# A change to a kernel

A Trainium2 kernel in raw Bass. Each change is traced through the code before it is run; then its result is given, and at the end why.

## The inputs

From the reference program:

~~~python
D_MODEL = 1024
BATCH = 1
SEQ = 256
DEPTH = 1
D_MIX = D_MODEL
HEAD_DIM = 64
G_WIDTH = D_MIX // 4
R_WIDTH = 3 * D_MIX // 8
M_WIDTH = D_MIX - G_WIDTH - R_WIDTH
G_HEADS = G_WIDTH // HEAD_DIM
R_HEADS = R_WIDTH // HEAD_DIM
M_HEADS = M_WIDTH // HEAD_DIM
CHUNK = 128
W_LORA = 64
A_LORA = 64
G_LORA = 128
CONV_K = 3
G_PROJ = 2 * G_WIDTH
R_PROJ = 3 * R_WIDTH + W_LORA + A_LORA + G_LORA
M_PROJ = 4 * M_WIDTH + 4 * M_HEADS
P_IN = G_PROJ + R_PROJ + M_PROJ
N_EXPERTS = 32
TOP_K = 4
D_FF = D_MODEL
SWIGLU_LIMIT = 7.0
SWIGLU_ALPHA = 1.702
MOE_BLOCK = 256
LN_EPS = 1e-5
RWKV_GN_EPS = 64e-5
DEEPNORM_ALPHA = (2 * DEPTH) ** 0.25
DEEPNORM_BETA = (8 * DEPTH) ** -0.25
kernel_name = 'hybrid_gmlp_rwkv7_mlstm_moe_encoder'
~~~

The reference program's inputs, by name, type and shape:

~~~text
x: float32 [1, 256, 1024]
w_in: float32 [1, 1024, 3480]
gmlp_ln_g: float32 [1, 256]
gmlp_ln_b: float32 [1, 256]
gmlp_ws: float32 [1, 4, 128, 128]
gmlp_bs: float32 [1, 4, 128]
rwkv_mu: float32 [1, 2, 1408]
rwkv_w0: float32 [1, 2, 384]
rwkv_w2: float32 [1, 2, 64, 384]
rwkv_a0: float32 [1, 2, 384]
rwkv_a2: float32 [1, 2, 64, 384]
rwkv_g2: float32 [1, 128, 384]
rwkv_k_k: float32 [1, 384]
rwkv_k_a: float32 [1, 384]
rwkv_r_k: float32 [1, 6, 64]
rwkv_ln_g: float32 [1, 384]
rwkv_ln_b: float32 [1, 384]
mlstm_conv_w: float32 [1, 3, 768]
mlstm_conv_b: float32 [1, 768]
mlstm_gate_b: float32 [1, 24]
mlstm_ln_g: float32 [1, 384]
w_out: float32 [1, 1024, 1024]
ln1_g: float32 [1, 1024]
ln1_b: float32 [1, 1024]
router_w: float32 [1, 1024, 32]
router_b: float32 [1, 32]
exp_w1: float32 [1, 32, 1024, 2048]
exp_b1: float32 [1, 32, 2048]
exp_w2: float32 [1, 32, 1024, 1024]
exp_b2: float32 [1, 32, 1024]
ln2_g: float32 [1, 1024]
ln2_b: float32 [1, 1024]
~~~

## The kernel

This version passes the check below. Parts that the changes do not touch are left out, as marked.

~~~python
import numpy as np
import concourse.bass as bass
from concourse import mybir
from contextlib import ExitStack
P = 128
D = 1024
S = 256
KD = D // P
NCH = S // P
HD = 64
RH = 6
RW = RH * HD
NP = RH // 2
GW = 256
NE = 32
TOPK = 4
SLOTS = 64
AHEAD = 8
MAXPASS = S // SLOTS
F = 1024
R0 = 512
M0 = R0 + 3 * RW + 256
PIN = M0 + 4 * RW + 24
LEVELS = (2, 4, 8, 16, 32, 64)
KAPPA = float(np.exp(-0.5))
ALPHA = 2.0 ** 0.25
LN_EPS = 1e-5
GN_EPS = 64e-5
BIG = 1e30
C_ID, C_BONE = 0, 128
C_MASK2 = 256
C_GM = C_MASK2 + 512
C_X2 = C_GM + 2 * len(LEVELS) * P
C_HSEL = C_X2 + 2 * P
C_SELM = C_HSEL + 2
C_ONES = C_SELM + RH * P
C_IOTA = C_ONES + P
NCONST = C_IOTA + P
def constants():
# ... lines 40 to 44 left out
    for d in range(2):
        before = (row < col) if d == 0 else (row > col)
        c[:, C_MASK2 + 256 * d:C_MASK2 + 256 * d + P] = before
        c[:, C_MASK2 + 256 * d + P:C_MASK2 + 256 * d + 256] = before | (row == col)
        late, early = (row, col) if d == 0 else (col, row)
        for n, m in enumerate(LEVELS):
            off = (late // (2 * m) == early // (2 * m)) & (late // m % 2 == 1) & (early // m % 2 == 0)
            o = C_GM + (d * len(LEVELS) + n) * P
            c[:, o:o + P] = off | (row == col)
        late, early = early, late
# ... lines 55 to 62 left out
ROWS = {}
# ... lines 64 to 68 left out
NROWS = _n
T_TILES = ([("C", 0, "v", 2), ("C", 128, "wa", 0), ("C", 256, "gd", 0)]
# ... lines 71 to 73 left out
MU_COL = {"r": 0, "k": 3, "v": 6, "wa": 9, "gd": 10}
NR = 11
NT = len(T_TILES)
PIECES = {"C": (R0 + 1024, 384, 2), "A": (R0, 512, 3), "B": (R0 + 512, 512, 4), "D": (M0, 512, 5),
          "E": (M0 + 512, 256, 0), "F": (M0 + 768, 384, 1), "G": (M0 + 1152, 408, 0), "H": (0, 512, 1)}
FILLS = ((0, 2, 0), (0, 3, 1), (1, 2, 0), (1, 3, 1), (0, 0, 2), (0, 1, 0), (1, 0, 2), (1, 1, 0))
OUT_ORDER = ((0, 1), (5, 6), (7, 2), (3, 4))
TOK_TILES = [(p, c) for p in "FGH" for c in range(NCH)]
def encoder_kernel(nc, t, out, dbg=None):
    f32 = mybir.dt.float32
    i32 = mybir.dt.int32
    ALU = mybir.AluOpType
    ACT = mybir.ActivationFunctionType
    X = mybir.AxisListType.X
    ctx = ExitStack()
    with ctx:
        def sem(name):
            return ctx.enter_context(nc.semaphore(name))
        SLOT = 4096
        ring = ctx.enter_context(nc.sbuf_tensor("ring", [P, 6 * SLOT], f32))
        POOLN = 28620
        pool_t = ctx.enter_context(nc.sbuf_tensor("pool", [P, POOLN], f32))
        bank = [ctx.enter_context(nc.psum_tensor(f"bank{i}", [P, 512], f32)) for i in range(8)]
        npass_i = ctx.enter_context(nc.sbuf_tensor("npass_i", [P, 1], i32))
        top = [0]
        def carve(n):
            o = top[0]
            top[0] += n
            assert top[0] <= POOLN, top[0]
            return o
        def view(o, *shape):
            n = int(np.prod(shape))
            a = pool_t[:, o:o + n]
            names = "abcd"[:len(shape)]
            if len(shape) == 1:
                return a
            return a.rearrange(f"p ({' '.join(names)}) -> p {' '.join(names)}",
                               **{k: v for k, v in zip(names[1:], shape[1:])})
        def rview(slot, o, *shape):
            n = int(np.prod(shape))
            a = ring[:, slot * SLOT + o:slot * SLOT + o + n]
            names = "abcd"[:len(shape)]
            if len(shape) == 1:
                return a
            return a.rearrange(f"p ({' '.join(names)}) -> p {' '.join(names)}",
                               **{k: v for k, v in zip(names[1:], shape[1:])})
        def pview(b, o, *shape):
            n = int(np.prod(shape))
            a = bank[b][:, o:o + n]
            names = "abcd"[:len(shape)]
            if len(shape) == 1:
                return a
            return a.rearrange(f"p ({' '.join(names)}) -> p {' '.join(names)}",
                               **{k: v for k, v in zip(names[1:], shape[1:])})
        def spread(a, n):
            return a.unsqueeze(len(a.shape)).broadcast_to(list(a.shape) + [n])
        cst = view(carve(NCONST), NCONST)
        x_tok = view(carve(2048), NCH, D)
        o_xT = carve(2048)
        xT = view(o_xT, KD, S)
        o_grp = carve(2048)
        grp = view(o_grp, NCH, D)
        pcol = view(carve(NROWS), NROWS)
        o_s = carve(1536)
# ... lines 138 to 169 left out
        pbuf = view(carve(768), 2, 384)
        sq = rview(4, 3840, NCH * 2, HD)
        gcolm = view(carve(2 * NCH * RH), 2, NCH, RH)
        emt = view(carve(NCH * RH * 2), 2, NCH, RH)
        gam = view(carve(4), 2, 2)
        own = view(carve(11), 11)
        sref = view(carve(4), 2, NCH)
        den = view(carve(4), 2, NCH)
        rec = view(carve(4), 2, NCH)
        bsum = view(carve(NCH * RH), NCH, RH)
        mix_top = top[0]
        sgq = view(o_grp, 6, S)
        kkraw = rview(4, 0, NP, S)
        kksq = rview(4, 768, NP, S)
        orw = view(o_vT, NCH, 2, HD)
        hm = view(o_vT + 256, NCH, 2, HD)
        ntmp = view(o_vT + 512, 2, NCH, HD)
        row0 = view(o_xT, 2, S)
        row1 = view(o_xT + 512, 2, S)
        row2 = view(o_xT + 1024, 2, S)
        row3 = view(o_xT + 1536, 2, S)
        prow = view(o_grp, P)
        wsraw = view(o_grp + 128, 4, P)
        nqT = rview(2, 0, 2, 4, 256)
        mpT = rview(2, 2048, 2, 4, 256)
        xm = rview(3, 0, 2, 4, P)
        oT = rview(3, 3584, NCH, P)
        xmT = rview(3, 1024, 2, 4, P)
        gm = rview(3, 2048, 2, 4, P)
        bktok = rview(3, 3072, 2, 2, P)
        srel = rview(4, 0, 2, S)
        s_exc = rview(4, 512, 2, S)
        e_inc = rview(4, 1024, 2, S)
        gsq = rview(3, 3584, NCH, GW)
        e_inv = rview(4, 1536, 2, S)
        kdir = rview(4, 2048, 2, S)
        tmpk = rview(4, 2560, 2, S)
        rrk = rview(4, 3072, S)
        kka = rview(4, 3328, S)
        kds = rview(4, 3584, S)
        ar_ = [rview(5, 1024 * b, 2, NCH, 2, P) for b in range(2)]
        ktz = [rview(5, 2048 + 512 * h, 2, NCH, P) for h in range(2)]
        btz = [rview(5, 3072 + 512 * h, 2, NCH, P) for h in range(2)]
        wout = [rview(h, 0, KD, 512) for h in range(2)]
        ln4 = view(o_s, 4, D)
        top[0] = o_m
        rw = view(carve(KD * NE), KD, NE)
        rb = view(carve(NE), NE)
        lg = view(carve(NCH * NE), NCH, NE)
        mx = view(carve(NCH * 8), NCH, 8)
        mgt = view(carve(NCH * NE), NCH, NE)
        meq = view(carve(NCH * NE), NCH, NE)
        mcum = view(carve(NCH * NE), NCH, NE)
        msk = view(carve(NCH * NE), NCH, NE)
        gates = view(carve(NCH * NE), NCH, NE)
        al_id = view(carve(P), P)
        posm = view(carve(NCH * (NE * MAXPASS + 1)), NCH, NE * MAXPASS + 1)
        gatex = view(carve(NCH * (NE * MAXPASS + 1)), NCH, NE * MAXPASS + 1)
# ... lines 228 to 243 left out
        assert top[0] <= POOLN
        w1s = [rview(q, 0, 2, 2 * F) for q in range(4)]
        w2s = [rview(4 + h, 0, 4, D) for h in range(2)]
        assert top[0] + SLOT <= POOLN
        w1x = [view(o, 2, 2 * F) for o in (top[0], o_s, o_xT)]
        ident = cst[:, C_ID:C_ID + P]
        bones = cst[:, C_BONE:C_BONE + P]
        ones = cst[:, C_ONES:C_ONES + P]
        hsel = cst[:, C_HSEL:C_HSEL + 2]
        def mask2(d):
            return cst[:, C_MASK2 + 256 * d:C_MASK2 + 256 * d + 256]
        def tri(d, inclusive):
            o = C_MASK2 + 256 * d + P * inclusive
            return cst[:, o:o + P]
        def gmask(d, n):
            o = C_GM + (d * len(LEVELS) + n) * P
            return cst[:, o:o + P]
        def par(name, i):
            return pcol[:, ROWS[name] + i:ROWS[name] + i + 1]
        LNO = {"gg": (0, GW), "gb": (GW, GW), "rg": (2 * GW, RW), "rb": (2 * GW + RW, RW),
# ... lines 264 to 267 left out
        s_small = sem("small_weights_loaded")
# ... lines 269 to 291 left out
        s_bon = sem("bonus_products_ready")
        s_prod = sem("products_done")
        s_prev = sem("products_evacuated")
        s_gps = sem("x2T_ready")
# ... lines 296 to 299 left out
        s_xn = sem("level_update_done")
        s_bk = sem("bk_transposed")
        s_bkev = sem("bk_evacuated")
        s_w = sem("w_done")
        s_wev = sem("w_evacuated")
# ... lines 305 to 361 left out
        s_one = sem("ones_ready")
        s_qk = sem("qk_ready")
        s_gtr2 = sem("tokens_transposed")
        s_htr = sem("hidden_transposed")
# ... lines 366 to 391 left out
        def row_bc(a):
            return a.unsqueeze(0).broadcast_to([P, a.shape[0]])
        block = ctx.enter_context(nc.Block())
        NPAR = 11
        @block.sync
        def _(sp):
            def load_piece(p):
                c0, n, slot = PIECES[p]
                sp.dma_start(rview(slot, 0, KD, n), w_in[:, :, c0:c0 + n]).then_inc(s_piece[p], 16)
            sp.dma_start(x_tok, x_d).then_inc(s_x, 16)
            load_piece("C")
# ... lines 403 to 417 left out
            def load_slot(e, q, odd):
                if q < 4:
                    src = ew1[e][q]
                    if q < 3 and odd:
                        sp.dma_start(w1x[q], src).then_inc(s_slotx[q], 16)
                    else:
                        sp.dma_start(w1s[q], src).then_inc(s_slot[q], 16)
                else:
                    sp.dma_start(w2s[q - 4], ew2[e][q - 4]).then_inc(s_slot[q], 16)
            def first_parts(e, it, odd):
                for q in range(3):
                    sp.wait_ge(s_w1, it * 4 + (q - 7))
                    load_slot(e, q, odd)
            def last_parts(e, it):
                sp.wait_ge(s_w1, it * 4)
                load_slot(e, 3, False)
                for q in range(4, 6):
                    sp.wait_ge(s_w2, it * 2 + (q - 5))
                    load_slot(e, q, False)
            def from_second(it0):
                with sp.Fori(0, AHEAD // 2) as e2:
                    for odd in range(2):
                        e = e2 * 2 + odd
                        first_parts(e + 2, it0 + e + 2, odd)
                        last_parts(e + 1, it0 + e + 1)
                last_parts(AHEAD + 1, it0 + (AHEAD + 1))
                with sp.Fori(AHEAD // 2, NE // 2 - 1) as e2:
                    for odd in range(2):
                        e = e2 * 2 + odd
                        first_parts(e + 2, it0 + e + 2, odd)
                        last_parts(e + 2, it0 + e + 2)
# ... lines 449 to 451 left out
            sp.wait_ge(s_grp, 7)
            for i, name in enumerate(("ln1_g", "ln1_b")):
                sp.dma_start(ln4[:, i], row_bc(t[name][0])).then_inc(s_late, 16)
            sp.dma_start(rw, t["router_w"][0].rearrange("(k p) e -> p k e", p=P)).then_inc(s_late, 16)
# ... lines 456 to 477 left out
            sp.wait_ge(s_gts, npass * NE)
            for i, name in enumerate(("ln2_g", "ln2_b")):
                sp.dma_start(ln4[:, 2 + i], row_bc(t[name][0])).then_inc(s_late2, 16)
            for c in range(NCH):
# ... lines 482 to 485 left out
        def _(act):
            A = nc.scalar.activation
# ... lines 488 to 504 left out
            for g in range(4):
                act.wait_ge(s_xtr, g + 1)
                A(xT[:, 2 * g:2 * g + 2, :], pview(g, 0, 2, S), ACT.Copy).then_inc(s_xev, 1)
            def base_of(i):
                act.wait_ge(s_proj, i + 1)
                if i >= 2:
                    act.wait_ge(s_shift, i - 1)
                piece, col, kind, j = T_TILES[i]
                if i < NR:
                    if i == 0:
                        act.wait_ge(s_pev, 2)
                    m = MU_COL[kind] + (j if kind in "rkv" else 0)
                    A(base[:, i % 2], bank[i % 4][:, 0:S], ACT.Copy, scale=own[:, m:m + 1]).then_inc(s_base, 1)
                else:
                    A(base[:, i % 2], bank[i % 4][:, 0:S], ACT.Identity, bias=par("cb", j),
                      scale=par("cw", 6 + j)).then_inc(s_base, 1)
            def z_sigmoids(pt):
                act.wait_ge(s_z, pt + 1)
                b = 4 + 2 * (pt % 2)
                for d in range(2):
                    A(sigw[:, pt, d], bank[b][:, S * d:S * d + S], ACT.Sigmoid, bias=par("w0", 3 * d + pt))
                    last = A(icl[:, pt, d], bank[b + 1][:, S * d:S * d + S], ACT.Sigmoid,
                             bias=par("a0", 3 * d + pt))
                last.then_inc(s_sig, 1)
            for i in range(NR):
                base_of(i)
                if i == 3:
                    act.wait_ge(s_shift, 2)
                    A(wa[0:64], wa[0:64], ACT.Tanh).then_inc(s_lora, 1)
                if i == 4:
                    act.wait_ge(s_shift, 3)
                    A(gd, gd, ACT.Sigmoid).then_inc(s_lora, 1)
            z_sigmoids(0)
            z_sigmoids(1)
            base_of(11)
            base_of(12)
            z_sigmoids(2)
            base_of(13)
            base_of(14)
            act.wait_ge(s_kmx, 2)
            A(kk, kk, ACT.Sqrt).then_inc(s_kkd, 1)
            act.wait_ge(s_vtr, 1)
            A(vtok[:, 0], bank[4][:, 0:RW], ACT.Copy)
            A(vtok[:, 1], bank[5][:, 0:RW], ACT.Copy).then_inc(s_vev, 1)
            base_of(15)
            base_of(16)
            act.wait_ge(s_vtr, 2)
            A(gate_r[:, 0], bank[6][:, 0:RW], ACT.Copy)
            A(gate_r[:, 1], bank[7][:, 0:RW], ACT.Copy).then_inc(s_vev, 1)
            act.wait_ge(s_shift, NT)
            A(sgq, qk, ACT.Sigmoid).then_inc(s_silu, 1)
            for j in range(4):
# ... lines 557 to 559 left out
                if piece == "F":
                    A(mv[:, c, :, 0:HD], b[:, 0:RW].rearrange("p (h e) -> p h e", h=RH), ACT.Copy).then_inc(s_base, 1)
                else:
                    A(osig[:, c], b[:, 0:RW], ACT.Sigmoid)
                    A(gt[:, c], b[:, RW:RW + 24], ACT.Copy).then_inc(s_base, 1)
            def inv_root(which):
                roots[0] += 1
                act.wait_ge(s_var, roots[0])
                v = stat[which][1]
                A(v, v, ACT.Ln).then_inc(s_ach, 1)
                achain[0] += 1
                act.wait_ge(s_ach, achain[0])
                A(v, v, ACT.Exp, scale=-0.5).then_inc(s_std, 1)
            def key_scales(pt):
                if pt:
                    act.wait_ge(s_bon, pt)
                A(rrk, rT[:, pt], ACT.Copy, scale=par("rk", pt))
                A(kka, kT[:, pt], ACT.Copy, scale=par("ka", pt)).then_inc(s_ksc, 1)
            def decay_exps(pt):
                act.wait_ge(s_rel, pt + 1)
                A(e_inv, srel, ACT.Exp, scale=KAPPA)
                A(e_inc, srel, ACT.Exp, scale=-KAPPA)
                A(gam[:, pt % 2], gam[:, pt % 2], ACT.Exp, scale=-KAPPA)
                A(s_exc, s_exc, ACT.Exp, scale=-KAPPA).then_inc(s_exp, 1)
            act.wait_ge(s_kk2, 1)
            key_scales(0)
            decay_exps(0)
            for j in (4, 5):
                act.wait_ge(s_proj, NT + j + 1)
                A(gel[:, j - 4], bank[(NT + j) % 4][:, 0:512], ACT.Gelu).then_inc(s_base, 1)
            act.wait_ge(s_grow, 1)
            A(row1[0:6], row1[0:6], ACT.Exp, scale=-1.0).then_inc(s_ach, 1)
            act.wait_ge(s_ach, 1)
            A(row1[0:6], row1[0:6], ACT.Ln, bias=1.0).then_inc(s_gact, 1)
            def factors(h):
                act.wait_ge(s_arg, h + 1)
                A(ebuf, ebuf, ACT.Exp, scale=-1.0).then_inc(s_de, 1)
            for pt in range(NP):
                for d in range(2):
                    act.wait_ge(s_bk, 2 * pt + d + 1)
                    for h in range(2):
                        hc = slice(HD * h, HD * h + HD)
                        last = A(bktok[:, d, :, hc], pview(4 * d + 2, 0, 2, 2, P)[:, :, h, hc], ACT.Copy)
                    last.then_inc(s_bkev, 1)
                for d in range(2):
                    act.wait_ge(s_x2, 2 * pt + d + 1)
                    A(xm[:, d], pview(1 + 4 * d, 0, 4, P), ACT.Copy).then_inc(s_xup, 1)
                for n in range(len(LEVELS)):
                    for d in range(2):
                        act.wait_ge(s_xn, 12 * pt + 2 * n + d + 1)
                        if n < len(LEVELS) - 1:
                            A(xm[:, d], pview(1 + 4 * d, 0, 4, P), ACT.Copy)
                        A(xmT[:, d], pview(2 + 4 * d, 0, 4, P), ACT.Copy).then_inc(s_xup, 1)
                    if n == 0 and pt:
                        inv_root("r")
                    if n == 1:
                        if pt == 0:
                            act.wait_ge(s_gcol, 1)
                            A(emt, emt, ACT.Exp, scale=-1.0).then_inc(s_gcev, 1)
# ... lines 619 to 627 left out
                for step in range(2):
                    for d in range(2):
                        c = d if step == 0 else 1 - d
                        act.wait_ge(s_w, 4 * pt + 2 * step + d + 1)
                        A(wbuf[:, d, c::2], pview(4 * d + 1, 0, 2, HD), ACT.Copy).then_inc(s_wev, 1)
                    for d in range(2):
                        c = d if step == 0 else 1 - d
                        act.wait_ge(s_u, 4 * pt + 2 * step + d + 1)
                        A(ubuf[:, d, c::2], pview(4 * d + 2, 256, 4, HD)[:, c::2], ACT.Copy).then_inc(s_uev, 1)
                    if step == 0:
                        for d in range(2):
                            act.wait_ge(s_h, 2 * pt + d + 1)
                            for h in range(2):
                                hp = slice(HD * h, HD * h + HD)
                                last = A(hst[hp, d, hp], bank[4 * d][hp, 0:HD], ACT.Copy, scale=gam[hp, pt % 2, d:d + 1])
                            last.then_inc(s_hev, 1)
                        if pt == NP - 1:
                            inv_root("m")
                act.wait_ge(s_o, pt + 1)
                A(oT, pview(3, 0, NCH, P), ACT.Copy).then_inc(s_oTe, 1)
            for g in range(3):
                act.wait_ge(s_gT, g + 1)
                A(xT[:, 2 * g:2 * g + 2, :], pview(g, 0, 2, S), ACT.Copy).then_inc(s_gTe, 1)
            inv_root("r")
            act.wait_ge(s_gT, 4)
            A(xT[:, 6:8, :], pview(3, 0, 2, S), ACT.Copy).then_inc(s_gTe, 1)
            def wide_root(n):
                act.wait_ge(s_var2, n)
                v = mvar[:, (n - 1) % 2, 1:2]
                achain[0] += 1
                A(v, v, ACT.Ln).then_inc(s_ach, 1)
                act.wait_ge(s_ach, achain[0])
                A(v, v, ACT.Exp, scale=-0.5).then_inc(s_std2, 1)
            for c in range(NCH):
                wide_root(c + 1)
                for q in range(2):
                    act.wait_ge(s_x1t, 2 * c + q + 1)
                    A(xT[:, 4 * q:4 * q + 4, P * c:P * c + P], pview(2 * c + q, 0, 4, P), ACT.Copy).then_inc(s_x1e, 1)
            act.wait_ge(s_rexp_in, 1)
            for c in range(NCH):
                last = A(gates[:, c], lg[:, c], ACT.Exp, bias=small[:, c:c + 1])
            last.then_inc(s_rexp, 1)
            act.wait_ge(s_gath, 1)
            A(xsr, bank[7][:, :], ACT.Copy).then_inc(s_xsr, 1)
            act.wait_ge(s_gtr2, 1)
            A(xs, pview(7, 0, 4, P), ACT.Copy).then_inc(s_xs, 1)
            act.wait_ge(s_moe, 2)
            npass = act.value_load(npass_i[0:1, 0:1], min_val=1, max_val=MAXPASS)
            with act.Fori(0, npass) as p:
                with act.Fori(0, NE) as e:
                    it = p * NE + e
                    act.wait_ge(s_gts, it + 1)
                    A(gT, bank[6][:, 0:S], ACT.Copy).then_inc(s_gtev, 1)
                    act.wait_ge(s_hg, it + 1)
                    A(sg, hr, ACT.Sigmoid, scale=1.702).then_inc(s_hs, 1)
                    act.wait_ge(s_gath, it + 2)
                    A(xsr, bank[7][:, :], ACT.Copy).then_inc(s_xsr, 1)
                    act.wait_ge(s_htr, it + 1)
                    A(hT, pview(4, 0, 4, P), ACT.Copy).then_inc(s_htev, 1)
                    act.wait_ge(s_gtr2, it + 2)
                    A(xs, pview(7, 0, 4, P), ACT.Copy).then_inc(s_xs, 1)
                    act.wait_ge(s_w2, it * 2 + 2)
                    A(ysb, bank[6][:, :], ACT.Copy).then_inc(s_yev, 1)
            wide_root(3)
            wide_root(4)
        @block.tensor
        def _(pe):
            mm = nc.tensor.matmul
            tr = nc.tensor.transpose
            pe.wait_ge(s_cst, 16)
            pe.wait_ge(s_x, 16)
            for g in range(4):
                for k in range(2):
                    for c in range(NCH):
                        last = tr(pview(g, 0, 2, S)[:, k, P * c:P * c + P],
                                  x_tok[:, c, P * (2 * g + k):P * (2 * g + k + 1)], ident)
                last.then_inc(s_xtr, 1)
            pe.wait_ge(s_par, 16 * NPAR)
            tr(bank[4][:, 0:NROWS], prow[0:NROWS, :], ident[0:NROWS, 0:NROWS])
            for g in range(4):
                last = tr(bank[5][:, P * g:P * g + P], wsraw[:, g], ident)
            last.then_inc(s_ptr, 1)
            pe.wait_ge(s_xev, 4)
            loaded = []
            def piece_ready(p):
                if p not in loaded:
                    pe.wait_ge(s_piece[p], 16)
                    loaded.append(p)
            def bank_free(i):
                if i >= 4:
                    if i - 4 < NT:
                        pe.wait_ge(s_shift, i - 3)
                    else:
                        pe.wait_ge(s_base, i - 3)
            def t_tile(i):
                p, col, _, _ = T_TILES[i]
                piece_ready(p)
                bank_free(i)
                w = rview(PIECES[p][2], 0, KD, PIECES[p][1])
                for k in range(KD):
                    last = mm(bank[i % 4][:, 0:S], w[:, k, col:col + P], xT[:, k], start=(k == 0), stop=(k == KD - 1))
                last.then_inc(s_proj, 1)
            def tok_tile(j):
                p, c = TOK_TILES[j]
                piece_ready(p)
                bank_free(NT + j)
                n = PIECES[p][1]
                w = rview(PIECES[p][2], 0, KD, n)
                for k in range(KD):
                    last = mm(bank[(NT + j) % 4][:, 0:n], xT[:, k, P * c:P * c + P], w[:, k, :],
                              start=(k == 0), stop=(k == KD - 1))
                last.then_inc(s_proj, 1)
            def z_tiles(pt):
                b = 4 + 2 * (pt % 2)
                if pt == 2:
                    pe.wait_ge(s_sig, 1)
                for d in range(2):
                    mm(bank[b][:, S * d:S * d + S], lora2[0:64, d, P * pt:P * pt + P], wa[0:64], start=True, stop=True)
                for d in range(2):
                    last = mm(bank[b + 1][:, S * d:S * d + S], lora2[64:128, d, P * pt:P * pt + P], wa[64:128],
                              start=True, stop=True)
                last.then_inc(s_z, 1)
# ... lines 750 to 763 left out
            mm(bank[7][:, 0:S], bones, kf[:, 512:768], start=True, stop=True).then_inc(s_ss, 1)
            t_tile(13)
            t_tile(14)
            pe.wait_ge(s_sig, 3)
            for c in range(NCH):
                for pt in range(NP):
                    last = tr(bank[4 + c][:, P * pt:P * pt + P], vT[:, pt, P * c:P * c + P], ident)
            last.then_inc(s_vtr, 1)
            t_tile(15)
            t_tile(16)
            pe.wait_ge(s_kmx, 2)
            pe.wait_ge(s_lora, 2)
            for c in range(NCH):
                last = mm(bank[6 + c][:, 0:RW], gd[:, P * c:P * c + P], g2, start=True, stop=True)
            last.then_inc(s_vtr, 1)
            for j in range(6):
                tok_tile(j)
            pe.wait_ge(s_base, NT + 4)
            pe.wait_ge(s_vev, 1)
            for k in range(4):
                for c in range(NCH):
                    last = tr(bank[4 + k // 2][0:RH, S * (k % 2) + P * c:S * (k % 2) + P * c + P],
                              gt[:, c, RH * k:RH * k + RH], ident)
            last.then_inc(s_gtr, 1)
            def m_rows(h):
                if h:
                    pe.wait_ge(s_pt, h)
                for d in range(2):
                    last = mm(bank[3][:, S * d:S * d + S], cst[0:RH, C_SELM + P * h:C_SELM + P * h + P],
                              row1[0:RH, d], start=True, stop=True)
                last.then_inc(s_mb, 1)
            def scores(h):
                pe.wait_ge(s_arg, h + 1)
                hp = slice(HD * (h % 2), HD * (h % 2) + HD)
                for sc in range(NCH):
                    last = mm(bank[3][:, S * sc:S * sc + S], qk[hp, 3 + h // 2, P * sc:P * sc + P], qk[hp, h // 2],
                              start=True, stop=True)
                last.then_inc(s_sc, 1)
            def weigh(h):
                pe.wait_ge(s_pt, h + 1)
                pe.wait_ge(s_bev, h // 2 + 1)
                if h:
                    pe.wait_ge(s_hn, h)
                nd = pview(7, 0, 2, NCH, 65)
                for d, c, parts in ((0, 0, ((0, 0),)), (0, 1, ((0, P), (1, S))),
                                    (1, 0, ((0, 0), (1, P))), (1, 1, ((1, S),))):
                    for n, (sc, col) in enumerate(parts):
                        last = mm(nd[:, d, c], pbuf[:, d, col:col + P], mv[:, sc, h], start=(n == 0),
                                  stop=(n == len(parts) - 1))
                last.then_inc(s_pv, 1)
            def gate_cols():
                pe.wait_ge(s_grow, 2)
                for kind, r in ((0, row3), (1, row0)):
                    for d in range(2):
                        for c in range(NCH):
                            i = 12 * (2 * kind + d) + RH * c
                            tr(bank[7][:, i:i + RH], r[0:RH, d, P * c:P * c + P], ident[0:RH, 0:RH])
            def scans_turned(pt):
                pe.wait_ge(s_oTe, pt + 1)
                pe.wait_ge(s_hn, 2 * pt + 2)
                for c in range(NCH):
                    last = tr(bank[7][:, P * c:P * c + P], oT[:, c], ident)
                last.then_inc(s_ot, 1)
            def bonus_sums(pt):
                if pt:
                    pe.wait_ge(s_oev, pt)
                pe.wait_ge(s_bon, pt + 1)
                for c in range(NCH):
                    last = mm(bank[7][:, 64 + 2 * c:66 + 2 * c], bon[:, pt, P * c:P * c + P], hsel, start=True, stop=True)
                last.then_inc(s_bs, 1)
            pe.wait_ge(s_base, NT + 6)
            pe.wait_ge(s_vev, 2)
            pe.wait_ge(s_grow, 1)
            pe.wait_ge(s_qk, 1)
            pe.wait_ge(s_one, 1)
            pe.wait_ge(s_msk_c, 16)
            for pt in range(NP):
                ar = ar_[pt % 2]
                pe.wait_ge(s_ops, pt + 1)
                for n, (d, f, b) in enumerate(FILLS):
                    h = f % 2
                    if f == 1:
                        pe.wait_ge(s_prev, 8 * pt + 1 + 2 * d)
                    for c in range(NCH):
                        last = mm(pview(4 * d + b, 0, 2, 256)[:, c], (ktz, btz)[f // 2][h][:, d, c],
                                  ar[:, d, c].rearrange("p a t -> p (a t)"), start=True, stop=True)
                    last.then_inc(s_prod, 1)
                    if n == 3 and pt:
                        scans_turned(pt - 1)
                for d in range(2):
                    pe.wait_ge(s_prev, 8 * pt + 5 + 2 * d)
                    for h in range(2):
                        tr(pview(4 * d + 2, 0, 2, 2, P)[:, 0, h], btz[h][:, d, d], ident)
                        last = tr(pview(4 * d + 2, 0, 2, 2, P)[:, 1, h], ktz[h][:, d, d], ident)
                    last.then_inc(s_bk, 1)
                for d in range(2):
                    pe.wait_ge(s_gps, 2 * pt + d + 1)
                    for j in range(4):
                        last = tr(pview(1 + 4 * d, 0, 4, P)[:, j], xmT[:, d, j], ident)
                    last.then_inc(s_x2, 1)
                for n in range(len(LEVELS)):
                    for d in range(2):
                        pe.wait_ge(s_xup, 14 * pt + 2 * n + d + 1)
                        if n == 0:
                            pe.wait_ge(s_prev, 8 * pt + 6 + 2 * d)
                        for j in range(4):
                            last = mm(pview(4 * d, 0, 4, P)[:, j], mpT[:, d, j, 0:P], xm[:, d, j], start=True, stop=True)
                        last.then_inc(s_a, 1)
                    if n == 1:
                        if pt == 0:
# ... lines 874 to 876 left out
                    for d in range(2):
                        pe.wait_ge(s_g, 12 * pt + 2 * n + d + 1)
                        if n == 0:
                            pe.wait_ge(s_bkev, 2 * pt + d + 1)
                        for j in range(4):
                            if n < len(LEVELS) - 1:
                                mm(pview(1 + 4 * d, 0, 4, P)[:, j], xmT[:, d, j], gm[:, d, j], start=True, stop=True)
                            last = mm(pview(2 + 4 * d, 0, 4, P)[:, j], gm[:, d, j], xmT[:, d, j], start=True, stop=True)
# ... lines 885 to 892 left out
                    if n == 4:
                        weigh(2 * pt + 1)
                    if n == 5 and pt == NP - 1:
                        pe.wait_ge(s_gv, 1)
                        for g in range(4):
# ... lines 898 to 900 left out
                def v_of(c, h):
                    return vtok[:, c, HD * (2 * pt + h):HD * (2 * pt + h) + HD]
                for step in range(2):
                    for d in range(2):
# ... lines 905 to 908 left out
                        if step == 1:
                            mm(w[:, 0:P], ar[:, d, c, 0], hst[:, d], start=True, stop=False)
                        for h in range(2):
                            last = mm(w[:, HD * h:HD * h + HD], nqT[:, d, 2 * h + c, 0:P], v_of(c, h), start=(step == 0),
# ... lines 913 to 923 left out
                    if step == 0:
                        for d in range(2):
                            pe.wait_ge(s_uev, 4 * pt + d + 1)
                            for h in range(2):
                                hp = slice(HD * h, HD * h + HD)
                                mm(bank[4 * d][hp, 0:HD], bktok[:, d, 0, hp], ubuf[:, d, 2 * h + d], start=True, stop=False)
                                last = mm(bank[4 * d][hp, 0:HD], bktok[:, d, 1, hp], v_of(d, h), start=False, stop=True)
                            last.then_inc(s_h, 1)
                pe.wait_ge(s_uev, 4 * pt + 4)
                if pt == NP - 1:
                    pe.wait_ge(s_grp, 5)
                for c in range(NCH):
                    for d in range(2):
# ... lines 937 to 940 left out
                        for h in range(2):
                            j = 2 * h + c
                            mm(bank[3][HD * h:HD * h + HD, P * c:P * c + P], v_of(c, h), nqT[:, d, j, P:2 * P],
                               start=False, stop=False)
                    last = mm(bank[3][:, P * c:P * c + P], hst[:, 1 - c], ar[:, 1 - c, c, 1], start=False, stop=True)
                last.then_inc(s_o, 1)
            pe.wait_ge(s_wout, 32)
            for g, (ka, kb) in enumerate(OUT_ORDER):
                pe.wait_ge(s_grp, 7 if g == 3 else 6)
                for n, k in enumerate((ka, kb)):
                    for c in range(NCH):
                        last = tr(pview(g, 0, 2, S)[:, n, P * c:P * c + P], grp[:, c, P * k:P * k + P], ident)
                last.then_inc(s_gT, 1)
                if g == 2:
# ... lines 955 to 971 left out
            for c in range(NCH):
                pe.wait_ge(s_x1, c + 1)
                for q in range(2):
                    for k in range(4):
                        last = tr(pview(2 * c + q, 0, 4, P)[:, k], x_tok[:, c, P * (4 * q + k):P * (4 * q + k + 1)], ident)
                    last.then_inc(s_x1t, 1)
                for k in range(KD):
# ... lines 979 to 993 left out
            def gather_rows():
                for c in range(NCH):
                    for hf in range(2):
                        last = mm(bank[7][SLOTS * hf:SLOTS * hf + SLOTS, :], sel[:, c], x_tok[:, c, 512 * hf:512 * hf + 512],
                                  start=(c == 0), stop=(c == NCH - 1))
                last.then_inc(s_gath, 1)
            def gather_turn(n):
                pe.wait_ge(s_xsr, n)
                for j in range(4):
                    o = 256 * (j // 2) + j % 2
                    last = tr(pview(7, 0, 4, P)[:, j], xsr[:, o:o + 255:2], ident)
                last.then_inc(s_gtr2, 1)
            def combine(c, stop):
                for hf in range(2):
                    hp = slice(SLOTS * hf, SLOTS * hf + SLOTS)
                    last = mm(bank[2 * c + hf][:, :], gT[hp, P * c:P * c + P], ysb[hp, :], start=False, stop=stop,
                              skip_group_check=True)
                return last
            def bias_rows(n):
                for g in range(n):
                    gp = slice(NE * g, NE * g + NE)
                    for hf in range(2):
                        last = mm(bank[4 + g][SLOTS * hf:SLOTS * hf + SLOTS, :], esel[gp],
                                  bias[gp, 512 * hf:512 * hf + 512], start=True, stop=False)
                return last
# ... lines 1019 to 1083 left out
        def _(pool):
# ... lines 1085 to 1091 left out
            def mask_factors(h):
                pool.wait_ge(s_de, h + 1)
                for d in range(2):
                    diag = ebuf[:, d].rearrange("p (b t) -> p b t", b=3)[:, 0::2]
                    last = nc.gpsimd.tensor_tensor(diag, diag, tri(d, 1).unsqueeze(1).broadcast_to([P, 2, P]), ALU.mult)
                last.then_inc(s_dm, 1)
            for pt in range(NP):
                for d in range(2):
                    pool.wait_ge(s_prev, 8 * pt + 2 + 2 * d)
                    m = mpT[:, d, :, 0:P]
                    nc.gpsimd.tensor_tensor(m, m, ident.unsqueeze(1).broadcast_to([P, 4, P]), ALU.add).then_inc(s_pch, 1)
                    pool.wait_ge(s_pch, 2 * pt + d + 1)
                    x2 = cst[:, C_X2 + P * d:C_X2 + P * d + P]
# ... lines 1105 to 1111 left out
        def _(dve):
            steps = [0]
            norms = [0]
            V = nc.vector
            def link(ins):
                steps[0] += 1
                ins.then_inc(s_dch, 1)
                dve.wait_ge(s_dch, steps[0])
            def norm_a(which, a, tmp, w, eps):
                g = a.shape[1]
                mean, var = stat[which][0][:, 0:g], stat[which][1][:, 0:g]
                link(V.tensor_reduce(mean, a, X, ALU.add))
                link(V.tensor_scalar(mean, mean, 1.0 / w, None, ALU.mult))
                link(V.tensor_tensor(a, a, spread(mean, w), ALU.subtract))
                link(V.tensor_tensor(tmp, a, a, ALU.mult))
                link(V.tensor_reduce(var, tmp, X, ALU.add))
                V.tensor_scalar(var, var, 1.0 / w, eps, ALU.mult, ALU.add).then_inc(s_var, 1)
            def norm_b(which, a, w):
                norms[0] += 1
                dve.wait_ge(s_std, norms[0])
                g = a.shape[1]
                link(V.tensor_tensor(a, a, spread(stat[which][1][:, 0:g], w), ALU.mult))
            def flat(a):
                return a.rearrange("p c h e -> p (c h) e")
            def rows(key, pt):
                o = LNO[key][0] + P * pt
                return wide(lnb[:, o:o + P], 2)
            def wide(a, n):
                return a.unsqueeze(1).broadcast_to([P, n] + list(a.shape[1:]))
# ... lines 1141 to 1181 left out
            def prep_scan(pt):
                dve.wait_ge(s_sig, pt + 1)
                for d in range(2):
                    for c in range(NCH):
                        o = srel[:, d, P * c:P * c + P]
                        i = sigw[:, pt, d, P * c:P * c + P]
                        if d:
                            o, i = o[:, ::-1], i[:, ::-1]
                        last = V.tensor_tensor_scan(o, ones, i, 0.0, ALU.mult, ALU.add)
                link(last)
            def prep_relative(pt):
                s4 = srel.rearrange("p d (c t) -> p d c t", c=NCH)
                V.tensor_scalar(sref[:, 0], s4[:, 0, :, P - 1], 0.5, None, ALU.mult)
                link(V.tensor_scalar(sref[:, 1], s4[:, 1, :, 0], 0.5, None, ALU.mult))
                V.tensor_tensor(gam[:, pt % 2], sref[:, :, 0], sref[:, :, 1], ALU.add)
                sf = srel.rearrange("p d (c t) -> p (d c) t", c=NCH)
                link(V.tensor_tensor(sf, sf, spread(sref.rearrange("p d c -> p (d c)"), P), ALU.subtract))
                V.tensor_tensor(s_exc, srel, sigw[:, pt], ALU.subtract).then_inc(s_rel, 1)
            def prep_keys(pt):
                dve.wait_ge(s_ksc, pt + 1)
                link(V.scalar_tensor_tensor(tmpk, icl[:, pt], -1.0, wide(kka, 2), ALU.add, ALU.mult))
                link(V.tensor_tensor(kdir, tmpk, wide(kT[:, pt], 2), ALU.add))
                link(V.tensor_tensor(kds, kdir[:, 0], kdir[:, 1], ALU.add))
                V.tensor_tensor(bon[:, pt], rrk, kds, ALU.mult).then_inc(s_bon, 1)
                link(V.tensor_tensor(tmpk, icl[:, pt], wide(kk[:, pt], 2), ALU.mult))
            def prep_operands(pt):
                ar = ar_[pt % 2]
                dve.wait_ge(s_exp, pt + 1)
                if pt:
                    dve.wait_ge(s_bk, 2 * pt)
                def by_chunk(a):
                    return a.rearrange("p d (c t) -> p d c t", c=NCH)
                for h in range(2):
                    own_half = hsel[:, h:h + 1]
                    V.scalar_tensor_tensor(ktz[h], by_chunk(kdir), own_half, by_chunk(e_inv), ALU.mult, ALU.mult)
                    V.scalar_tensor_tensor(btz[h], by_chunk(tmpk), own_half, by_chunk(e_inv), ALU.mult, ALU.mult)
                for d in range(2):
                    V.scalar_tensor_tensor(ar[:, d, :, 0], by_chunk(s_exc)[:, d], -1.0,
                                           kk[:, pt].rearrange("p (c t) -> p c t", c=NCH), ALU.mult, ALU.mult)
                    last = V.tensor_tensor(ar[:, d, :, 1], by_chunk(e_inc)[:, d],
                                           rT[:, pt].rearrange("p (c t) -> p c t", c=NCH), ALU.mult)
                last.then_inc(s_ops, 1)
            dve.wait_ge(s_msk_c, 16)
            prep_scan(0)
            prep_relative(0)
            prep_keys(0)
            dve.wait_ge(s_silu, 1)
            V.tensor_tensor(qk[:, 0:3], qk[:, 0:3], sgq[:, 0:3], ALU.mult)
            V.scalar_tensor_tensor(qk[:, 3:6], sgq[:, 3:6], HD ** -0.5, qk[:, 3:6], ALU.mult, ALU.mult).then_inc(s_qk, 1)
            prep_operands(0)
            dve.wait_ge(s_gtr, 1)
            dve.wait_ge(s_small, 64)
            r0, r1, r2, r3 = row0[0:RH], row1[0:RH], row2[0:RH], row3[0:RH]
            for d in range(2):
                V.tensor_scalar(r3[:, d], bank[4][0:RH, S * d:S * d + S], gbias[0:RH, d:d + 1], None, ALU.add)
                last = V.tensor_scalar(r0[:, d], bank[5][0:RH, S * d:S * d + S], gbias[0:RH, 2 + d:3 + d], None, ALU.add)
            link(last)
            V.scalar_tensor_tensor(r1, r0, -1.0, r0, ALU.mult, ALU.max).then_inc(s_grow, 1)
            def gate_rows():
                dve.wait_ge(s_gact, 1)
                link(V.scalar_tensor_tensor(r0, r0, 0.0, r1, ALU.min, ALU.subtract))
                for d in range(2):
                    a, b = r0[:, d], r2[:, d]
                    if d:
                        a, b = a[:, ::-1], b[:, ::-1]
                    on = ones[0:RH, 0:1].broadcast_to([RH, S])
                    last = V.tensor_tensor_scan(b, on, a, 0.0, ALU.mult, ALU.add)
# ... lines 1249 to 1258 left out
            def gmlp_out():
                dve.wait_ge(s_gmix, 1)
                for g in range(4):
                    last = V.scalar_tensor_tensor(grp[:, :, HD * g:HD * g + HD], pview(3, P * g, NCH, HD), par("bs", g),
                                                  gel[:, :, HD * g:HD * g + HD], ALU.add, ALU.mult)
                last.then_inc(s_grp, 1)
            def args(h):
                dve.wait_ge(s_mb, h + 1)
                if h:
                    dve.wait_ge(s_pt, h)
                for d, col, sc, t0, n in ((0, 0, 0, 0, S), (0, S, 1, P, P), (1, 0, 0, 0, P), (1, P, 1, 0, S)):
                    last = V.tensor_scalar(ebuf[:, d, col:col + n], bank[3][:, S * d + t0:S * d + t0 + n],
                                           gcolm[:, d, sc, h:h + 1], 0.0, ALU.subtract, ALU.max)
                last.then_inc(s_arg, 1)
            def weights(h):
                dve.wait_ge(s_sc, h + 1)
                dve.wait_ge(s_dm, h + 1)
                if h:
                    dve.wait_ge(s_pv, h)
                for d, col, src, n in ((0, 0, 0, S), (0, S, S + P, P), (1, 0, 0, P), (1, P, S, S)):
                    last = V.tensor_tensor(pbuf[:, d, col:col + n], ebuf[:, d, col:col + n], bank[3][:, src:src + n], ALU.mult)
                last.then_inc(s_pt, 1)
# ... lines 1281 to 1294 left out
            def scans_out(pt):
                dve.wait_ge(s_ot, pt + 1)
                V.tensor_copy(orw, pview(7, 0, NCH, 2, HD)).then_inc(s_oev, 1)
                dve.wait_ge(s_oev, pt + 1)
            def mlstm_norm_b(pt):
                norm_b("m", flat(hm), HD)
                h2 = hm.rearrange("p c h e -> p c (h e)")
                link(V.tensor_tensor(h2, h2, rows("mg", pt), ALU.mult))
                V.tensor_tensor(grp[:, :, GW + RW + P * pt:GW + RW + P * pt + P], h2, osig[:, :, P * pt:P * pt + P],
                                ALU.mult).then_inc(s_grp, 1)
            def rwkv_norm_b(pt):
                norm_b("r", flat(orw), HD)
                o2 = orw.rearrange("p c h e -> p c (h e)")
                link(V.tensor_tensor(o2, o2, rows("rg", pt), ALU.mult))
                link(V.tensor_tensor(o2, o2, rows("rb", pt), ALU.add))
                link(V.tensor_tensor(sq, vtok[:, :, P * pt:P * pt + P].rearrange("p c (h e) -> p c h e", h=2),
                                     spread(bsum[:, :, 2 * pt:2 * pt + 2], HD), ALU.mult))
                link(V.tensor_tensor(o2, o2, sq.rearrange("p (c h) e -> p c (h e)", c=NCH), ALU.add))
                V.tensor_tensor(grp[:, :, GW + P * pt:GW + P * pt + P], o2, gate_r[:, :, P * pt:P * pt + P],
                                ALU.mult).then_inc(s_grp, 1)
            dve.wait_ge(s_lnb, 80)
            for pt in range(NP):
                for n, (d, f, b) in enumerate(FILLS):
                    dve.wait_ge(s_prod, 8 * pt + n + 1)
                    h = f % 2
                    V.tensor_tensor((nqT, mpT)[f // 2][:, d, 2 * h:2 * h + 2], pview(4 * d + b, 0, 2, 256),
                                    wide(mask2(d), 2), ALU.mult).then_inc(s_prev, 1)
                for n in range(len(LEVELS)):
                    for d in range(2):
                        dve.wait_ge(s_a, 12 * pt + 2 * n + d + 1)
# ... lines 1325 to 1398 left out
            iota = cst[:, C_IOTA:C_IOTA + P]
            V.tensor_scalar(al_id, ident, ALPHA, None, ALU.mult).then_inc(s_al, 1)
            link(V.memset(hot[0:3 * NE], 0.0))
            for i in range(MAXPASS):
# ... lines 1403 to 1481 left out
_INS = ["x", "w_in", "gmlp_ln_g", "gmlp_ln_b", "gmlp_ws", "gmlp_bs", "rwkv_mu", "rwkv_w0", "rwkv_w2", "rwkv_a0",
# ... lines 1483 to 1485 left out
DEBUG = False
def kernel(**inputs):
# ... lines 1488 to 1492 left out
    for name in _INS:
        a = np.ascontiguousarray(inputs[name])
        arrays[f"in_{name}"] = a
        t[name] = nc.dram_tensor(f"in_{name}", a.shape, mybir.dt.from_np(a.dtype), kind="ExternalInput").ap()
    arrays["in_consts"] = constants()
    t["consts"] = nc.dram_tensor("in_consts", (P, NCONST), f32, kind="ExternalInput").ap()
    out = nc.dram_tensor("out", (1, S, D), f32, kind="ExternalOutput").ap()
    dbg = {"grp": nc.dram_tensor("dbg_grp", (S, D), f32, kind="ExternalOutput").ap()} if DEBUG else None
# ... lines 1501 to 1504 left out
~~~

## The check

Each version is built for the chip and then run in the instruction-level simulator with its race detector on. The run must end, and the outputs must be finite and agree with the reference within bounds. A version can fail by a data race, a semaphore race, a deadlock, NaN or inf, wrong values, a read of memory that it has not written, or a refusal by the build. The simulator fills memory that was never written with NaN and refuses most reads of bytes that still belong to an earlier tile.

## Change 1, to the kernel above

~~~diff
--- before.py
+++ after.py
@@ -184,10 +184,10 @@
         orw = view(o_vT, NCH, 2, HD)
         hm = view(o_vT + 256, NCH, 2, HD)
         ntmp = view(o_vT + 512, 2, NCH, HD)
-        row0 = view(o_xT, 2, S)
-        row1 = view(o_xT + 512, 2, S)
-        row2 = view(o_xT + 1024, 2, S)
-        row3 = view(o_xT + 1536, 2, S)
+        row0 = view(o_grp, 2, S)
+        row1 = rview(5, 3072, 2, S)
+        row2 = view(o_grp + 512, 2, S)
+        row3 = view(o_grp + 1024, 2, S)
         prow = view(o_grp, P)
         wsraw = view(o_grp + 128, 4, P)
         nqT = rview(2, 0, 2, 4, 256)
@@ -208,8 +208,8 @@
         kka = rview(4, 3328, S)
         kds = rview(4, 3584, S)
         ar_ = [rview(5, 1024 * b, 2, NCH, 2, P) for b in range(2)]
-        ktz = [rview(5, 2048 + 512 * h, 2, NCH, P) for h in range(2)]
-        btz = [rview(5, 3072 + 512 * h, 2, NCH, P) for h in range(2)]
+        kt = rview(5, 2048, 2, NCH, P)
+        bt = rview(5, 2560, 2, NCH, P)
         wout = [rview(h, 0, KD, 512) for h in range(2)]
         ln4 = view(o_s, 4, D)
         top[0] = o_m
@@ -526,6 +526,7 @@
                     last = A(icl[:, pt, d], bank[b + 1][:, S * d:S * d + S], ACT.Sigmoid,
                              bias=par("a0", 3 * d + pt))
                 last.then_inc(s_sig, 1)
+            nc.scalar.preload_act_table_set("sigmoid_and_others")
             for i in range(NR):
                 base_of(i)
                 if i == 3:
@@ -581,12 +582,14 @@
                 A(e_inc, srel, ACT.Exp, scale=-KAPPA)
                 A(gam[:, pt % 2], gam[:, pt % 2], ACT.Exp, scale=-KAPPA)
                 A(s_exc, s_exc, ACT.Exp, scale=-KAPPA).then_inc(s_exp, 1)
+            nc.scalar.preload_act_table_set("natural_log_exp_and_others")
             act.wait_ge(s_kk2, 1)
             key_scales(0)
             decay_exps(0)
             for j in (4, 5):
                 act.wait_ge(s_proj, NT + j + 1)
                 A(gel[:, j - 4], bank[(NT + j) % 4][:, 0:512], ACT.Gelu).then_inc(s_base, 1)
+            nc.scalar.preload_act_table_set("natural_log_exp_and_others")
             act.wait_ge(s_grow, 1)
             A(row1[0:6], row1[0:6], ACT.Exp, scale=-1.0).then_inc(s_ach, 1)
             act.wait_ge(s_ach, 1)
@@ -597,10 +600,7 @@
             for pt in range(NP):
                 for d in range(2):
                     act.wait_ge(s_bk, 2 * pt + d + 1)
-                    for h in range(2):
-                        hc = slice(HD * h, HD * h + HD)
-                        last = A(bktok[:, d, :, hc], pview(4 * d + 2, 0, 2, 2, P)[:, :, h, hc], ACT.Copy)
-                    last.then_inc(s_bkev, 1)
+                    A(bktok[:, d], pview(4 * d + 2, 0, 2, P), ACT.Copy).then_inc(s_bkev, 1)
                 for d in range(2):
                     act.wait_ge(s_x2, 2 * pt + d + 1)
                     A(xm[:, d], pview(1 + 4 * d, 0, 4, P), ACT.Copy).then_inc(s_xup, 1)
@@ -667,6 +667,7 @@
             for c in range(NCH):
                 last = A(gates[:, c], lg[:, c], ACT.Exp, bias=small[:, c:c + 1])
             last.then_inc(s_rexp, 1)
+            nc.scalar.preload_act_table_set("sigmoid_and_others")
             act.wait_ge(s_gath, 1)
             A(xsr, bank[7][:, :], ACT.Copy).then_inc(s_xsr, 1)
             act.wait_ge(s_gtr2, 1)
@@ -688,6 +689,7 @@
                     A(xs, pview(7, 0, 4, P), ACT.Copy).then_inc(s_xs, 1)
                     act.wait_ge(s_w2, it * 2 + 2)
                     A(ysb, bank[6][:, :], ACT.Copy).then_inc(s_yev, 1)
+            nc.scalar.preload_act_table_set("natural_log_exp_and_others")
             wide_root(3)
             wide_root(4)
         @block.tensor
@@ -776,7 +778,7 @@
             for c in range(NCH):
                 last = mm(bank[6 + c][:, 0:RW], gd[:, P * c:P * c + P], g2, start=True, stop=True)
             last.then_inc(s_vtr, 1)
-            for j in range(6):
+            for j in range(5):
                 tok_tile(j)
             pe.wait_ge(s_base, NT + 4)
             pe.wait_ge(s_vev, 1)
@@ -785,6 +787,7 @@
                     last = tr(bank[4 + k // 2][0:RH, S * (k % 2) + P * c:S * (k % 2) + P * c + P],
                               gt[:, c, RH * k:RH * k + RH], ident)
             last.then_inc(s_gtr, 1)
+            tok_tile(5)
             def m_rows(h):
                 if h:
                     pe.wait_ge(s_pt, h)
@@ -840,22 +843,23 @@
             for pt in range(NP):
                 ar = ar_[pt % 2]
                 pe.wait_ge(s_ops, pt + 1)
-                for n, (d, f, b) in enumerate(FILLS):
-                    h = f % 2
-                    if f == 1:
+                for n in range(0, len(FILLS), 2):
+                    d, f, _ = FILLS[n]
+                    if f == 0:
                         pe.wait_ge(s_prev, 8 * pt + 1 + 2 * d)
                     for c in range(NCH):
-                        last = mm(pview(4 * d + b, 0, 2, 256)[:, c], (ktz, btz)[f // 2][h][:, d, c],
-                                  ar[:, d, c].rearrange("p a t -> p (a t)"), start=True, stop=True)
-                    last.then_inc(s_prod, 1)
-                    if n == 3 and pt:
+                        for h in range(2):
+                            hp = slice(HD * h, HD * h + HD)
+                            last = mm(pview(4 * d + FILLS[n + h][2], 0, 2, 256)[:, c], (kt, bt)[f // 2][hp, d, c],
+                                      ar[hp, d, c].rearrange("p a t -> p (a t)"), start=True, stop=True)
+                            if c == 1:
+                                last.then_inc(s_prod, 1)
+                    if n == 2 and pt:
                         scans_turned(pt - 1)
                 for d in range(2):
                     pe.wait_ge(s_prev, 8 * pt + 5 + 2 * d)
-                    for h in range(2):
-                        tr(pview(4 * d + 2, 0, 2, 2, P)[:, 0, h], btz[h][:, d, d], ident)
-                        last = tr(pview(4 * d + 2, 0, 2, 2, P)[:, 1, h], ktz[h][:, d, d], ident)
-                    last.then_inc(s_bk, 1)
+                    tr(pview(4 * d + 2, 0, 2, P)[:, 0], bt[:, d, d], ident)
+                    tr(pview(4 * d + 2, 0, 2, P)[:, 1], kt[:, d, d], ident).then_inc(s_bk, 1)
                 for d in range(2):
                     pe.wait_ge(s_gps, 2 * pt + d + 1)
                     for j in range(4):
@@ -1211,10 +1215,8 @@
                     dve.wait_ge(s_bk, 2 * pt)
                 def by_chunk(a):
                     return a.rearrange("p d (c t) -> p d c t", c=NCH)
-                for h in range(2):
-                    own_half = hsel[:, h:h + 1]
-                    V.scalar_tensor_tensor(ktz[h], by_chunk(kdir), own_half, by_chunk(e_inv), ALU.mult, ALU.mult)
-                    V.scalar_tensor_tensor(btz[h], by_chunk(tmpk), own_half, by_chunk(e_inv), ALU.mult, ALU.mult)
+                V.tensor_tensor(kt, by_chunk(kdir), by_chunk(e_inv), ALU.mult)
+                V.tensor_tensor(bt, by_chunk(tmpk), by_chunk(e_inv), ALU.mult)
                 for d in range(2):
                     V.scalar_tensor_tensor(ar[:, d, :, 0], by_chunk(s_exc)[:, d], -1.0,
                                            kk[:, pt].rearrange("p (c t) -> p c t", c=NCH), ALU.mult, ALU.mult)
~~~

### Trace

1. Hunks in diff order.
 - `row0`, `row2`, `row3` move from `o_xT` to `o_grp` (words 0, 512, 1024). `row1` moves to ring slot 5, words 3072 to 3583.
 - `ktz[2]`, `btz[2]` become `kt` (slot 5, 2048 to 2559) and `bt` (2560 to 3071).
 - ACT gets five `preload_act_table_set` calls.
 - The ACT copy into `bktok` becomes one copy of `pview(4*d+2, 0, 2, P)`.
 - On PE, `tok_tile(5)` moves behind the `s_gtr` transposes.
 - The product loop goes by pairs with 64-partition operands, banks from `FILLS`, increments on `s_prod`, and the `s_prev` wait moves to `f == 0`.
 - The bk transposes become two per d.
 - DVE writes `kt` and `bt` with `tensor_tensor`, without `hsel`.

2. Rows in `o_grp`. `sgq = view(o_grp, 6, S)` covers words 0 to 1535, exactly the three moved rows. ACT writes `sgq` before `s_silu`. DVE waits `s_silu`, reads it in both `qk` updates, then runs `prep_operands(0)`, waits `s_gtr`, and only then writes r3 and r0. Reader and later writer sit on DVE, whose queue is strict FIFO according to the Trainium skill's tensor page. This is an overwrite after a read, with all of `prep_operands(0)` in between; no value is consumed from an unfinished write. `prow` and `wsraw` in the same bytes are read by PE before `s_ptr`, long before.

3. Do results written to `grp` destroy rows still needed? `grp` chunk 0 is words 0 to 1023, chunk 1 is 1024 to 2047. PE reads `row3` and `row0` in `gate_cols`, behind `s_grow >= 2`. The mLSTM result needs `weigh`, which needs `args(h)`, which reads `gcolm`, filled from the transposes of `gate_cols`. So `mlstm_norm_b(0)`, writing words 640 to 767, follows it. RWKV results need `scans_turned(0)`, issued in pt = 1, while `gate_cols` belongs to pt = 0. `gmlp_out` waits `s_gmix`; the PE block behind `s_gv` stands at n == 5 of the last pt. The body of `gate_rows` is partly left out, but it is DVE work before its own `s_grow` increment, on which `gate_cols` depends.

4. `row1` in slot 5. `m_rows` reads it up to h = 5, the reason it cannot sit in `grp`. Slot 5 also holds `ar_` (0 to 2047), `kt`, `bt`; 3072 to 3583 is disjoint from all. Piece D was there first: its tiles precede `s_shift >= NT`, which ACT awaited before `s_silu`, which DVE awaited. What of the later load `w2s[1] = rview(5, 0, 4, D)`? It covers all 4096 words, `ar_[0]` included, which PE reads in the last `s_o` group of pt = 2. Its exact wait is on lines left out, but any wait that frees `ar_[0]` comes after `m_rows(5)` in PE order, and matmuls complete in order. ACT touches `row1[0:6]` only behind `s_grow >= 1`.

5. `tok_tile(5)` behind the transposes. It reads `xT`, and DVE can now write the rows as soon as `s_gtr` is 1. Under the old addresses that would overlap; with the new ones no row is in `xT`. The next printed writes of `xT` are the `s_gTe` copies, far later. With NT = 17 its bank is 22 % 4 = 2, and `bank_free` waits `s_base >= 19`, already covered by `s_base >= 21`. The transposes write banks 4 and 5. ACT's Gelu for j = 4 waits `s_proj >= 22`, for j = 5 waits 23. Before that ACT waits `s_kk2` and `s_rel`, which DVE gives without `s_gtr`. `gt` comes from tiles j = 2, 3, so `s_base >= 21` needs no tile 5. No cycle forms.

6. Product pairs, first trip pt = 0. n = 0: d 0, f 2, `bt`, h 0 to bank 0, h 1 to bank 1. n = 2: banks 4 and 5. n = 4: `kt`, banks 2 and 0 after `s_prev >= 1`. n = 6: banks 6 and 4 after `s_prev >= 3`. Bank 0 was evacuated by fill 0 (count 1), bank 4 by fill 2 (count 3), so both values are right. In pt = 1 they are 9 and 11, in pt = 2 17 and 19, with eight evacuations a trip. DVE's evacuation of fill 0 needs only `s_prod >= 8*pt+1`, so the earlier wait cannot lock.

7. Row tiles: h 0 uses partitions 0 to 63, h 1 uses 64 to 127. The PSUM page of the Trainium skill warns that two row tiles writing one bank × quadrant together collide. Inside a pair the order is c0h0, c0h1, c1h0, c1h1: each bank sees one row tile. Across pairs bank 0 changes from rows 0 to rows 64 only behind the `s_prev` wait, bank 4 likewise. Bank 2 at pt = 0 last held `tok_tile(5)`, released by `s_base >= NT + 6`. At later pt it held u, released by `s_uev >= 4*pt+4`.

8. Counting: `if c == 1` increments for h 0 then h 1, two per pair, eight per trip. Matmuls complete in program order by the TensorE page of the skill, so count 1 covers both chunks of h 0 and count 2 both of h 1. DVE then reads bank 0 while PE may write bank 1, different banks. Each chunk is a single start-and-stop matmul in its own 256 columns, so clearing bits harms nothing. `scans_turned` after pair n = 2 follows fill 3 as before.

9. Values and shapes: lhsT `[64,128]`, rhs `[64,256]`, both from the same start partition 0 or 64, output 128 partitions. The old mask zeroed the other half, so a 64-row contraction gives the same sum. `hsel` is used elsewhere still.

10. Transposes and copy: `bt[:, d, d]` goes to columns 0 to 127, `kt[:, d, d]` to 128 to 255 of bank 4d+2, after `s_prev` 8pt+5+2d (fills 4 and 6, the evacuations of banks 2 and 6). The copy fills `bktok[:, d]` of shape 2 × 128, kinds b then k. Readers take `bktok[:, d, 0, hp]` with u and `[.., 1, hp]` with v, the same channels as the old halves.

11. `kt`, `bt` writes: inputs `kdir` and `tmpk` were linked, `e_inv` comes behind `s_exp`. Overwriting in pt ≥ 1 waits `s_bk >= 2*pt`; products and transposes are the only readers, all issued by then. Shapes are `[P,2,2,128]` each, all starting at partition 0.

12. Preloads: sets named are shipped ones; Tanh, Sigmoid and Copy fit the first, Ln, Exp and Copy the second. Sqrt and Gelu need other sets, which are loaded before the activation. No semaphore is touched and `s_ach` counts stay.

13. Weighing: no step left a fault open. The riskiest new access is the row-tiled write of `kt` products into bank 0 and bank 4, held by `pe.wait_ge(s_prev, 8 * pt + 1 + 2 * d)`. Next is the row placement, held by the `gate_cols` to `gcolm` chain. Remaining doubt lies in lines not printed. The forecast is a pass.

Verdict before the run: it passes the check (chance of passing: 88 in 100).

### Result

The version failed with a data race.

~~~text
RaceCondition: Single-core race (core 0)
WRITE(pool) without proper synchronization with prior op READ(pool) which is DVE instruction #80, but this WRITE is only synchronized with DVE instructions through #78.
Prior Instruction I-2856 : DVE TensorScalarPtr out=[dt.float32@pool_set+21321:[[28620, 128], [1, 768]]] in=[dt.float32@pool_set+8450:[[28620, 128], [1, 768]], 0.125, dt.float32@pool_set+21321:[[28620, 128], [1, 768]]] op0=AluOpType.mult reverse0=False op1=AluOpType.mult reverse1=False apply_transpose=False is_tensor_scalar_addr=False is_scalar_tensor_tensor=True is_tensor_tensor_scan=False negate_second_output=False  update:S[qk_ready]++1
Current Instruction I-2866 : DVE TensorScalarPtr wait:S[small_weights_loaded]>=64 out=[dt.float32@pool_set+8706:[[28620, 6], [1, 256]]] in=[dt.float32@bank4_set:[[512, 6], [1, 256]], dt.float32@pool_set+27269:[[28620, 6], [1, 1]]] op0=AluOpType.add reverse0=False op1=AluOpType.bypass reverse1=False apply_transpose=False is_tensor_scalar_addr=False is_scalar_tensor_tensor=False is_tensor_tensor_scan=False negate_second_output=False 
~~~

## Trying a fix

Trace step 2 named this very pair and called it ordered because both ends sit on DVE. The prior read is #80, the `qk[:, 3:6]` update, reading `sgq` words 8450 to 9217. The current write starts at 8706, which is `o_grp` 7682 plus 1024: `row3`. Queue order is no wait: synchronisation reaches only #78. Moving the rows onto `sgq` set it off. `row0` overlaps the read of the first update (#79), and `row2` overlaps both, so one repair must cover all three before the first row write. `qk_ready` is already raised by #80, the later of the two readers, so a DVE wait on it supplies this without a new semaphore and keeps the new row placement.

~~~diff
--- before.py
+++ after.py
@@ -1232,4 +1232,5 @@
             V.scalar_tensor_tensor(qk[:, 3:6], sgq[:, 3:6], HD ** -0.5, qk[:, 3:6], ALU.mult, ALU.mult).then_inc(s_qk, 1)
             prep_operands(0)
+            dve.wait_ge(s_qk, 1)
             dve.wait_ge(s_gtr, 1)
             dve.wait_ge(s_small, 64)
~~~

The wait on `s_qk` puts completion of both `qk` updates before any write of `row0`, `row2` or `row3`. The increment comes from an earlier DVE instruction, so no cycle can form and no count changes. The remaining risk is a second fault that this race hid, such as an unordered reuse of the rows by `grp` results, the row-tiled products, or the later load over `row1`; the printed waits appear to hold all of these. Chance of passing: 86 in 100.

The patched version passed the check.

The run confirms that ordering both `qk` updates before the row writes clears the race; it was not run on a chip. The wait cures the fault and gives up only overlap of the row writes with a late `qk` update. Directly before `prep_operands(0)` would order the same. "must cover all three before the first row write" is too strong: `row2` is first written in `gate_rows`, behind `link(last)`.

## Why change 1 failed

The rule comes from the race message: for this race detector, queue order alone does not order a later DVE write behind an earlier DVE read; a wait that covers the read's completion does. The waits between, on `s_exp`, `s_gtr` and `s_small`, carry no such completion, and PE awaits `s_qk` only after raising `s_gtr`. Before the change the rows lay in `o_xT`, apart from `sgq`, so no wait was needed.

On a chip (not run), six DVE operations stand between the two. The tensor page gives VectorE a strict FIFO, the VectorE page describes a pipe drain, and one intervening operation removed the stale read measured there. That case is read-after-write, so harmlessness here is an inference: likely only the checker objects.

The trace in hindsight. Step 2 found the exact overlap, then closed it with "Reader and later writer sit on DVE, whose queue is strict FIFO". Order of issue was taken for completion.

The printed code argued against that: `link` makes DVE wait on its own `s_dch` after operations whose results or bytes the next ones use. The second `qk` update raises a semaphore too, yet no printed DVE line of the failing version awaits it. The patched version adds that one wait and leaves the placement as it was.

Step 13 ranked the PSUM row tiles as the top risk and covered the row placement only by the `gate_cols` chain, which concerns later users of the rows and not the earlier reader of their bytes.

Step 5 says that DVE gives `s_kk2` without `s_gtr`; the lines that increment `s_kk2` are not printed, so that part was unsupported.

To carry over. When a raw Bass change moves a buffer onto bytes that the same engine read earlier, look for a wait that covers completion of that last read. Queue order and intervening operations did not satisfy this race detector.
